# A change to a kernel

A Trainium2 kernel in Tile. Each change is traced through the code before it is run; then its result is given, and at the end why.

## The inputs

From the reference program:

~~~python
D_MODEL = 1024
BATCH = 1
SEQ = 512
DEPTH = 1
ATTN_HEADS = 8
ATTN_KV_HEADS = 2
ATTN_GROUP = ATTN_HEADS // ATTN_KV_HEADS
ATTN_HEAD_DIM = 64
ATTN_WIDTH = ATTN_HEADS * ATTN_HEAD_DIM
KV_WIDTH = ATTN_KV_HEADS * ATTN_HEAD_DIM
WINDOW = 128
ATTN_BLOCK = 128
HGRN_HEADS = 4
HGRN_DK = 128
HGRN_DV = 128
HGRN_WIDTH = HGRN_HEADS * HGRN_DK
HGRN_V_WIDTH = HGRN_HEADS * HGRN_DV
HGRN_CHUNK = 32
N_BRANCHES = 2
IN_WIDTH = ATTN_WIDTH + 2 * KV_WIDTH + 2 * HGRN_WIDTH + 2 * HGRN_V_WIDTH + N_BRANCHES * D_MODEL
PEER_HEADS = 8
PEER_N_KEYS = 128
PEER_N_EXPERTS = PEER_N_KEYS * PEER_N_KEYS
PEER_KEY_DIM = 128
PEER_TOPK = 16
PEER_TOKEN_BLOCK = 128
EPS = 1e-6
MASK_VALUE = -1e30
NSA_HEADS = 8
NSA_KV_GROUPS = 2
NSA_HPG = NSA_HEADS // NSA_KV_GROUPS
NSA_HEAD_DIM = 64
NSA_WIDTH = NSA_HEADS * NSA_HEAD_DIM
NSA_KV_WIDTH = NSA_KV_GROUPS * NSA_HEAD_DIM
CMP_BLOCK = 32
CMP_STRIDE = 16
CMP_HIDDEN = 128
SLC_BLOCK = 64
SLC_TOPK = 16
WINDOW_2 = 512
N_BRANCH = 3
MLA_HEADS = 8
def setup_inputs(seed=0):
    out = dict(first_inputs(seed))
    for name, value in second_inputs(seed + 1).items():
        if name != "x":
            out[name + "_2"] = value
    return out
def setup_inputs(seed=0):
    import zlib
    import numpy as np
    out = dict(_drawn_inputs(seed))
    spreads = {}
    factors = {'hgrn_lb_logits': 4.482,
     'hgrn_norm_g': 3.29,
     'norm_final_g': 2.875,
     'ada_b_2': 8.0,
     'norm_g_2': 8.0,
     'cmp_pos_2': 8.0,
     'cmp_k_w1_2': 6.258,
     'cmp_k_w2_2': 5.691,
     'q_norm_g_2': 8.0,
     'w_q_up_2': 2.933,
     'kv_norm_g_2': 8.0,
     'final_norm_g_2': 2.843}
    for name, (base, spread) in spreads.items():
        noise = np.random.default_rng([zlib.crc32(name.encode()), seed]).standard_normal(out[name].shape)
        drawn = base * np.exp(spread * noise) if base else spread * noise
        out[name] = __import__('jax').numpy.asarray(drawn.astype(out[name].dtype))
    for name, factor in factors.items():
        out[name] = (out[name] * factor).astype(out[name].dtype)
    return out
~~~

## The kernel

This version passes the check below. Parts that the changes do not touch are left out, as marked.

~~~python
import itertools
import math
from contextlib import ExitStack
import numpy as np
import concourse.bass as bass
import concourse.tile as tile
from concourse import mybir
from concourse._compat import with_exitstack
F32 = mybir.dt.float32
F32R = mybir.dt.float32r
BF = mybir.dt.bfloat16
I32 = mybir.dt.int32
# ... lines 13 to 17 left out
S = 512
D = 1024
NT = S // 128
# ... lines 21 to 25 left out
class Base:
# ... lines 27 to 31 left out
        self.flip, self.slot, self.slots = 0, -1, []
    def loads(self, ctx, bufs):
        self.wp = ctx.enter_context(self.tc.tile_pool(name="wp", bufs=bufs, reuse_waits="tile"))
    def splits(self, ctx, bufs, side=None):
# ... lines 36 to 49 left out
    def split(self, hi, lo, src, engine=None):
        self.nc.scalar.activation(hi, src, AF.Copy)
        (engine or self.nc.vector).tensor_tensor(lo, src, hi.bitcast(F32), op=OP.subtract)
# ... lines 53 to 55 left out
        raw = self.wp.tile([128, 1024], F32, name="raw")
        self.nc.sync.dma_start(raw[:, :n], src)
        return raw
    def parts(self, raw, n=1024, engine=None):
        self.slot = (self.slot + 1) % len(self.slots)
# ... lines 61 to 63 left out
        self.split(hi[:, :n], lo[:, :n], raw[:, :n], engine)
# ... lines 65 to 82 left out
    def proj_f(self, w, h, nk=KT, off=0, n=S):
# ... lines 84 to 154 left out
def block1(K):
    nc, tc, A = K.nc, K.tc, K.A
    x_v = A["x"].rearrange("(t p) d -> p t d", p=128)
    with ExitStack() as bctx:
        K.psum(bctx, mm=2, sc=2, tp=2, o=2)
        xt = K.xp.tile([128, NT, D], F32, name="x1")
        h = [K.hp.tile([128, KT, S], F32R, name="hT_hi"), K.hp.tile([128, KT, S], F32R, name="hT_lo")]
        W = A["w_in"]
        first = []
        ga = bctx.enter_context(tc.tile_pool(name="ga", bufs=1)).tile([128, KT, S], F32, name="ga")
        with tc.manual_schedule(), tc.tile_pool(name="nrm", bufs=1, reuse_waits="tile") as T0:
# ... lines 166 to 202 left out
            for tt in range(NT + 2):
# ... lines 204 to 212 left out
                if tt in (3, 4):
                    first.append(K.parts(raw.pop(0), engine=nc.gpsimd))
        P = bctx.enter_context(tc.tile_pool(name="b1", bufs=1))
        sinks = P.tile([128, 8], F32, name="sinks")
        nc.sync.dma_start(sinks, bcast(A["attn_sinks"]))
        gh_col = P.tile([128, 1], F32, name="gh_col")
        nc.sync.dma_start(gh_col, A["hgrn_norm_g"])
        lbl = P.tile([128, 2, 4], F32, name="lbl")
        csil = P.tile([128, D], F32, name="csil")
        nc.sync.dma_start(lbl, A["hgrn_lb_logits"])
        lm = P.tile([128, 4], F32, name="lm")
        le = P.tile([128, 2, 4], F32, name="le")
        lb = P.tile([128, 4], F32, name="lb")
        omlb = P.tile([128, 4], F32, name="omlb")
# ... lines 227 to 238 left out
        def to_tok(pool, dst, p):
            f = pool.tile([128, S], F32, name="ttk", bufs=1)
# ... lines 241 to 246 left out
        vh = P.tile([128, HG_H, NT, 128], F32, name="vh")
        qh = P.tile([128, HG_H, S], F32, name="qh")
        kh = P.tile([128, HG_H, S], F32, name="kh")
        hgs = P.tile([128, HG_H, S], F32, name="hgs")
        def fill_hgrn():
# ... lines 252 to 256 left out
            for hh in range(HG_H):
                to_tok(P, vh[:, hh], col_f())
                yield
            for hh in range(HG_H):
                K.copy(hgs[:, hh], col_f())
                yield
        actx = ExitStack()
        Q = actx.enter_context(tc.tile_pool(name="attn", bufs=1, reuse_waits="tile"))
        qT = Q.tile([128, 4, S], F32, name="qT")
        kT = Q.tile([128, S], F32, name="kT")
        av = Q.tile([128, NT, 128], F32, name="av")
        K.copy(kT, col_f())
        to_tok(P, av, col_f())
        for j in range(4):
            K.copy(qT[:, j], col_f())
        ya = [P.tile([128, 4, S], F32R, name="y_hi"), P.tile([128, 4, S], F32R, name="y_lo")]
        negm = P.tile([128, NT, 8], F32, name="negm")
        sums = P.tile([128, NT, 8], F32, name="sums")
        yo = Q.tile([128, NT, 512], F32, name="yo")
        class Pair:
            def __init__(self, tt, j, o):
                self.tt, self.j, self.o = tt, j, o
                self.k0 = max(tt - 1, 0)
                self.n = (tt + 1 - self.k0) * 128
                self.heads = [(i, j + 4 * i, slice(i * 64, (i + 1) * 64)) for i in range(2)]
            def scores(self):
                tt, n = self.tt, self.n
                sc = [K.bank("sc")[:, :n] for _ in range(2)]
                for i, hh, ps_ in self.heads:
                    nc.tensor.matmul(sc[i], qT[ps_, self.j, tt * 128:(tt + 1) * 128],
                                     kT[ps_, self.k0 * 128:(tt + 1) * 128], start=True, stop=False)
                for i, hh, ps_ in self.heads:
                    nc.tensor.matmul(sc[i], K.identb, abias[:, hh, 256 - n:], start=False, stop=True)
                m = Q.tile([128, 2], F32, name="sm_m", bufs=3)
                for i, hh, ps_ in self.heads:
                    nc.vector.tensor_reduce(m[:, i:i + 1], sc[i], axis=AX.X, op=OP.max)
                    nc.vector.tensor_scalar(m[:, i:i + 1], m[:, i:i + 1], 0.125, sinks[:, hh:hh + 1], op0=OP.mult, op1=OP.max)
                    nc.vector.tensor_scalar(negm[:, tt, hh:hh + 1], m[:, i:i + 1], -1.0, None, op0=OP.mult)
                self.p = [Q.tile([128, 256], F32, name="sm_p", bufs=2) for _ in range(2)]
                for i, hh, ps_ in self.heads:
                    nc.scalar.activation(self.p[i][:, :n], sc[i], AF.Exp, bias=negm[:, tt, hh:hh + 1], scale=0.125,
                                         accum_out=sums[:, tt, hh:hh + 1])
            def turn(self):
                self.pt = []
                for p in self.p:
                    tp = K.bank("tp")
                    for c in range(0, self.n, 128):
                        nc.tensor.transpose(tp[:, c:c + 128], p[:, c:c + 128], K.ident)
                    self.pt.append(Q.tile([128, 256], F32, name="sm_pt", bufs=4))
                    K.copy(self.pt[-1][:, :self.n], tp[:, :self.n])
            def values(self):
                for i, hh, ps_ in self.heads:
                    for c in range(self.n // 128):
                        nc.tensor.matmul(self.o[:, (2 * self.j + i) * 64:(2 * self.j + i + 1) * 64],
                                         self.pt[i][:, c * 128:(c + 1) * 128], av[:, self.k0 + c, ps_],
                                         start=c == 0, stop=(c + 1) * 128 == self.n)
                if self.j == 3:
                    finish(self.tt, self.o)
        def finish(tt, o):
            es = Q.tile([128, 8], F32, name="es", bufs=2)
            nc.vector.tensor_tensor(es, negm[:, tt], sinks, op=OP.add)
            nc.scalar.activation(es, es, AF.Exp)
            nc.vector.tensor_tensor(es, es, sums[:, tt], op=OP.add)
            nc.vector.reciprocal(es, es)
            nc.vector.tensor_tensor(yo[:, tt].rearrange("p (j g d) -> p g j d", g=2, d=64),
                                    o.rearrange("p (j g d) -> p g j d", g=2, d=64),
                                    es.rearrange("p (g j) -> p g j", g=2)[:, :, :, None].to_broadcast([128, 2, 4, 64]),
                                    op=OP.mult)
        def attention():
            last = None
            for tt in range(NT):
                o = K.bank("o")
                for j in range(4):
                    u = Pair(tt, j, o)
                    u.scores()
                    yield 2.0
                    u.turn()
                    if last:
                        last.values()
                    last = u
            last.values()
            for j in range(4):
                p = K.bank("tp")
                for tt in range(NT):
# ... lines 341 to 347 stand in the diff
        actx.close()
        gh = K.xp.tile([128, KT, S], F32, name="gh", tag="x1")
        WP = A["w_proj"]
        def fill_gates():
            ada = modulation(K, P, csil)
            for c in range(KT):
                K.copy(ga[:, c], col_f())
                yield
                next(ada)
            nc.scalar.activation(ga, ga, AF.Sigmoid)
            for c2 in range(4):
                w = K.granule(WP[c2])
                for cc in range(2):
                    c = c2 * 2 + cc
                    p = K.proj_f(w, ya, 4, cc * 512)
                    nc.vector.tensor_tensor(ga[:, c], ga[:, c], p, op=OP.mult)
                yield
                next(ada)
            for c in range(KT):
                K.copy(gh[:, c], col_f())
                yield
                next(ada)
            for _ in ada:
                pass
        hctx = ExitStack()
        T = hctx.enter_context(tc.tile_pool(name="hgrn", bufs=1, reuse_waits="tile"))
        NC = S // CH
        cmask = T.tile([128, 128], I32, name="bmask")
        nc.vector.memset(cmask, 0)
        for j in range(4):
            js = slice(j * CH, (j + 1) * CH)
            nc.vector.tensor_scalar(cmask[js, js], K.jp[js, js], 0.0, None, op0=OP.is_ge)
        scm = T.tile([128, NC, CH], F32, name="scm")
        nc.vector.memset(scm, 1.0)
        nc.vector.memset(scm[:, :, 0:1], 0.0)
        at = T.tile([128, NT, 128], F32, name="at")
        nc.vector.memset(at, 0.0)
        lf = T.tile([128, HG_H, S], F32, name="lf")
        nc.scalar.activation(lf, qh, AF.Sigmoid)
        nc.vector.tensor_tensor(qh, qh, lf, op=OP.mult)
        nc.scalar.activation(lf, hgs, AF.Sigmoid)
        nc.vector.tensor_tensor(hgs, hgs, lf, op=OP.mult)
        nc.scalar.activation(lf, kh, AF.Sigmoid)
        for hh in range(HG_H):
            nc.vector.tensor_scalar(lf[:, hh], lf[:, hh], omlb[:, hh:hh + 1], lb[:, hh:hh + 1],
                                    op0=OP.mult, op1=OP.add)
            nc.vector.tensor_scalar(kh[:, hh], lf[:, hh], -1.0, 1.0, op0=OP.mult, op1=OP.add)
        nc.scalar.activation(lf, lf, AF.Ln)
        def hgrn(yh):
            for hh in range(HG_H):
                b = T.tile([128, S], F32, name="b")
                nc.vector.tensor_tensor_scan(b, scm.rearrange("p a b -> p (a b)"), lf[:, hh], 0.0,
                                             op0=OP.mult, op1=OP.add)
                b3 = b.rearrange("p (c t) -> p c t", t=CH)
                blast = b3[:, :, CH - 1:CH]
                e = T.tile([128, S], F32, name="e", bufs=2)
                qd = T.tile([128, S], F32, name="qd")
                nc.scalar.activation(e, b, AF.Exp)
                nc.vector.tensor_tensor(qd, qh[:, hh], e, op=OP.mult)
                e = T.tile([128, S], F32, name="e", bufs=2)
                ki = T.tile([128, S], F32, name="ki")
                nc.scalar.activation(e, b, AF.Exp, scale=-1.0)
                nc.vector.tensor_tensor(ki, kh[:, hh], e, op=OP.mult)
                dec = T.tile([128, NC], F32, name="dec")
                nc.scalar.activation(dec, blast.rearrange("p c t -> p (c t)"), AF.Exp)
                e = T.tile([128, S], F32, name="e", bufs=2)
                nc.vector.tensor_tensor(e.rearrange("p (c t) -> p c t", t=CH), blast.to_broadcast([128, NC, CH]),
                                        b3, op=OP.subtract)
                nc.scalar.activation(e, e, AF.Exp)
                ke = T.tile([128, S], F32, name="ke")
                nc.vector.tensor_tensor(ke, kh[:, hh], e, op=OP.mult)
                yield 1.0
                p = K.bank("sc")
                for tt in range(NT):
                    ts = slice(tt * 128, (tt + 1) * 128)
                    nc.tensor.matmul(p[:, ts], ki[:, ts], qd[:, ts], start=True, stop=True)
                nc.vector.copy_predicated(at, cmask[:, None, :].to_broadcast([128, NT, 128]),
                                          p.rearrange("p (a b) -> p a b", b=128))
                p = K.bank("tp")
                for tt in range(NT):
                    ts = slice(tt * 128, (tt + 1) * 128)
                    nc.tensor.transpose(p[:, ts], ke[:, ts], K.ident)
                keT = T.tile([128, NT, 128], F32, name="keT")
                K.copy(keT.rearrange("p a b -> p (a b)"), p)
                yield 1.0
                st = T.tile([128, NC, 128], F32, name="st")
                nc.gpsimd.memset(st[:, 0], 0.0)
                ds = [K.bank("sc" if j < 2 else "tp") for j in range(4)]
                for c in range(NC - 1):
                    tt, j = divmod(c, 4)
                    js = slice(j * CH, (j + 1) * CH)
                    nc.tensor.matmul(ds[j][:, tt * 128:(tt + 1) * 128], keT[js, tt], vh[js, hh, tt], start=True, stop=True)
                for tt in range(NT):
                    for j in range(4):
                        c, cs = tt * 4 + j, slice(tt * 128, (tt + 1) * 128)
                        if c == 0:
                            nc.vector.tensor_copy(st[:, 1], ds[j][:, cs])
                        elif c + 1 < NC:
                            nc.vector.scalar_tensor_tensor(st[:, c + 1], st[:, c], dec[:, c:c + 1], ds[j][:, cs],
                                                           op0=OP.mult, op1=OP.add)
                yield 1.0
                o = K.bank("o")
                for tt in range(NT):
                    nc.tensor.matmul(o[:, tt * 128:(tt + 1) * 128], at[:, tt], vh[:, hh, tt], start=tt == 0, stop=False)
                for c in range(NC):
                    tt, j = divmod(c, 4)
                    nc.tensor.matmul(o[j * 32:(j + 1) * 32, tt * 128:(tt + 1) * 128], qd[:, c * CH:(c + 1) * CH], st[:, c],
                                     start=False, stop=c >= NC - 4, tile_position=(0, j * 32))
                o3 = o.rearrange("p (t v) -> p t v", v=128)
                sq = T.tile([128, NT, 128], F32, name="sq", tag="e", bufs=2)
                nc.scalar.activation(sq.rearrange("p a b -> p (a b)"), o, AF.Square)
                hss = T.tile([128, NT], F32, name="hss")
                nc.vector.tensor_reduce(hss, sq, axis=AX.X, op=OP.add)
                hr = T.tile([128, NT], F32, name="hr")
                K.rsqrt_mean(hr, hss, 128)
                y = T.tile([128, NT, 128], F32, name="y", tag="ki")
                nc.vector.tensor_tensor(y, o3, hr[:, :, None].to_broadcast([128, NT, 128]), op=OP.mult)
                yield 1.0
                p = K.bank("tp")
                for tt in range(NT):
                    nc.tensor.transpose(p[:, tt * 128:(tt + 1) * 128], y[:, tt], K.ident)
                f = T.tile([128, S], F32, name="yf", tag="e", bufs=2)
                nc.vector.scalar_tensor_tensor(f, p, gh_col, hgs[:, hh], op0=OP.mult, op1=OP.mult)
                K.split(yh[0][:, hh], yh[1][:, hh], f)
# ... lines 472 to 478 stand in the diff
        nc.scalar.activation(gh, gh, AF.Sigmoid)
        mh = [K.hp.tile([128, KT, S], F32R, name="hT_hi"), K.hp.tile([128, KT, S], F32R, name="hT_lo")]
        for c2 in range(4):
            w = K.granule(WP[4 + c2])
            for cc in range(2):
                c = c2 * 2 + cc
                p = K.proj_f(w, yh, 4, cc * 512)
                nc.vector.tensor_tensor(gh[:, c], gh[:, c], p, op=OP.mult)
                nc.gpsimd.tensor_tensor(gh[:, c], gh[:, c], ga[:, c], op=OP.add)
                K.split(mh[0][:, c], mh[1][:, c], gh[:, c])
        w_out = [K.granule(A["w_out"][g]) for g in range(2)]
        hctx.close()
    return mh, w_out
PH, PK, TOPK = 8, 128, 16
LENS = [TOPK // (i + 1) for i in range(TOPK)]
OFFS = [sum(LENS[:i]) for i in range(TOPK)]
NCAND = sum(LENS)
ND = 3
NDT = ND * 128
AHEAD = 42
USTEP = (1, 3, 5)
OHL = 2
FS = 4
FC = 26
FU = 40
PER_B, PER_C = (1.0, 1.5)
TAIL = 14
RATE = 2.7
GB = 4
UF, VF = 2, 2
OT = 8
GT = 32
GA = 4
SCRATCH = {"modrows": (3, D), "gates": (NDT // (GT), 128, PK, GT), "x1_spill": (S, D)}
def top16(K, pool, work, n, tag):
    nc = K.nc
    rest = [pool.tile([128, n], F32, name="rest_" + tag, bufs=len(work)) for _ in work]
    for vals, idx, src in work:
        nc.vector.max(out=vals[:, 0:8], in_=src)
    for (vals, idx, src), r in zip(work, rest):
        nc.vector.match_replace(out=r, in_to_replace=vals[:, 0:8], in_values=src, imm_value=-3.0e38)
    for vals, idx, src in work:
        nc.vector.max_index(out=idx[:, 0:8], in_max=vals[:, 0:8], in_values=src)
    for (vals, idx, src), r in zip(work, rest):
        nc.vector.max(out=vals[:, 8:16], in_=r)
    for (vals, idx, src), r in zip(work, rest):
        nc.vector.max_index(out=idx[:, 8:16], in_max=vals[:, 8:16], in_values=r)
def peer(K, mh, w_out):
    with ExitStack() as ctx:
        ctx.enter_context(K.tc.manual_schedule())
        return peer_body(K, mh, w_out, ctx)
def peer_body(K, mh, w_out, ctx):
    nc, tc, A = K.nc, K.tc, K.A
    K.psum(ctx, mm=4, tp=2, o=2)
    P = ctx.enter_context(tc.tile_pool(name="peer", bufs=1))
    idx0 = P.tile([128, PH * TOPK], I32, name="idx0")
    gate0 = P.tile([128, PH * TOPK], F32, name="gate0")
    act0 = P.tile([128, PH * TOPK], F32, name="act0")
    w0 = P.tile([128, PH * TOPK], F32, name="w0")
    sctx = ctx.enter_context(ExitStack())
    h0 = P.tile([128, D], F32, name="h0")
    x1d = A["x1_spill"].rearrange("(t p) d -> p t d", p=128)
    uctx = ctx.enter_context(ExitStack())
    U = uctx.enter_context(tc.tile_pool(name="usplit", bufs=2, reuse_waits="tile", side="right"))
    acts, up = {}, {}
    act0_ = P.tile([128, NDT], F32, name="act_0")
    def u_stream():
        raw, ws = {}, {}
        def fetch(a):
            if a < PK:
                raw[a] = K.fetch(A["peer_uT"][a])
        def split(a):
            if a >= PK or a in ws:
                return
            engine = nc.gpsimd if a < FC else None
            if a < FS:
                ws[a] = [U.tile([128, 1024], F32R, name="u" + n) for n in ("hi", "lo")]
                K.split(*ws[a], raw.pop(a), engine)
            else:
                ws[a] = K.parts(raw.pop(a), engine=engine)
# ... lines 559 to 587 left out
        K.slot = 1
# ... lines 589 to 639 left out
    with tc.tile_pool(name="route", bufs=1, reuse_waits="tile") as R:
# ... lines 641 to 650 left out
        If = R.tile([128, 2, PH, TOPK + 1], F32, name="If")
        nc.gpsimd.memset(If, 0.0)
        V = R.tile([128, NT, 2, PH, TOPK], F32, name="V")
        I = R.tile([128, NT, 2, PH, TOPK], U32, name="I")
# ... lines 655 to 661 left out
        for c in range(NQ + 2):
# ... lines 663 to 671 left out
            if c < NQ:
                qs[c] = RA.tile([128, S], F32, name="q", bufs=2)
# ... lines 674 to 683 left out
        slots = sctx.enter_context(tc.tile_pool(name="slots", bufs=1, reuse_waits="tile", side="right"))
# ... lines 685 to 712 left out
            at = RB.tile(kh, BF, name="at")
# ... lines 714 to 804 left out
        st = None
# ... lines 806 to 826 left out
    with tc.tile_pool(name="gbuild", bufs=1, reuse_waits="tile") as G:
# ... lines 828 to 868 left out
    def first_tile():
# ... lines 870 to 876 left out
        h2.extend([K.hp.tile([128, KT, S], F32R, name="hT_hi"), K.hp.tile([128, KT, S], F32R, name="hT_lo")])
        yield
        junk = E.tile([128, D], BF, name="junk", bufs=1)
        yield from norms_2(K, x[0], rows, E.tile([128, D], F32, name="gath", bufs=GB), junk, h2, 0, "o")
# ... lines 881 to 886 left out
    vraw, vw, wp = {}, {}, {}
# ... lines 888 to 1042 left out
def block2(K, x, h, wq, out):
    nc, tc, A = K.nc, K.tc, K.A
    with ExitStack() as ctx:
        K.psum(ctx, mm=2, sc=2, tp=2, o=2)
        P = ctx.enter_context(tc.tile_pool(name="b2", bufs=1, reuse_waits="tile"))
        gates = P.tile([128, NT, 24], F32, name="gates")
        has = P.tile([128, 1], F32, name="has")
        cm = P.tile([128, NT, NCMP], BF, name="cm")
        ci = P.tile([128, NCMP], F32, name="ci")
# ... lines 1052 to 1055 left out
        oN = P.tile([128, NT, 512], F32, name="oN")
        qn = P.tile([128, 4, S], F32, name="qn")
        kn = P.tile([128, 2, S], F32, name="kn")
        vn = P.tile([128, NT, 256], F32, name="vn")
        kcF = P.tile([128, 32], F32, name="kcF")
        vc = P.tile([128, 128], F32, name="vc")
# ... lines 1062 to 1069 left out
        with ExitStack() as c1:
            K.splits(c1, 6, "right")
            with tc.tile_pool(name="b2p", bufs=1, reuse_waits="tile", side="right") as T:
# ... lines 1073 to 1112 left out
        T = actx.enter_context(tc.tile_pool(name="att2", bufs=1, reuse_waits="tile"))
# ... lines 1114 to 1277 left out
            mt = late["T"].tile([128, 4, 128], F32, name="mt", bufs=2)
# ... lines 1279 to 1289 left out
        def latents(T, tmp):
# ... lines 1291 to 1297 left out
            lat = late["lat"] = [T.tile([128, 3, S], F32R, name="lat_hi"), T.tile([128, 3, S], F32R, name="lat_lo")]
            p = yield from proj_steps(next(ws), 56)
            g = tmp.tile([128, S], F32, name="sq", bufs=4)
# ... lines 1301 to 1303 left out
            for k in range(3):
# ... lines 1305 to 1320 left out
                sqs.append(tmp.tile([128, S], F32, name="sq", bufs=4))
# ... lines 1322 to 1336 left out
        def blocks():
            with tc.tile_pool(name="cmp", bufs=1, reuse_waits="tile", side="right") as T:
# ... lines 1339 to 1443 left out
            junk = late["T"].tile([128, D], BF, name="sqj")
# ... lines 1445 to 1464 left out
                    t = late["T"].tile([128, 512], F32, name="mt", bufs=2)
# ... lines 1466 to 1490 left out
        def fill():
            with ExitStack() as r:
                R = r.enter_context(tc.tile_pool(name="mla", bufs=1, reuse_waits="tile", side="right"))
                with tc.tile_pool(name="sqs", bufs=1, reuse_waits="tile", side="right") as tmp:
# ... lines 1495 to 1497 left out
                late["heads"] = [M.tile([96, MLA_H, S], F32, name=n) for n in ("kF", "qF")]
                late["heads"].append(M.tile([128, NT, 512], F32, name="vm"))
                late["z"] = [M.tile([128, 4, S], F32, name="z0")]
                yield from gates_z(late["z"][0], 0)
                yield from heads(R)
            late["T"] = Z = ctx.enter_context(tc.tile_pool(name="b2z", bufs=1, reuse_waits="tile", side="right"))
            late["z"].append(Z.tile([128, 4, S], F32, name="z1"))
# ... lines 1505 to 1509 left out
            late["m"] = [K.hp.tile([128, KT, S], F32R, name="hT_hi"), K.hp.tile([128, KT, S], F32R, name="hT_lo")]
# ... lines 1511 to 1604 left out
def kernel(**inputs):
# ... lines 1606 to 1612 left out
    out = nc.dram_tensor("out_0_dram", (S, D), F32, kind="ExternalOutput").ap()
# ... lines 1614 to 1618 left out
    return r.results[0]["out_0_dram"].reshape(1, S, D)
~~~

## The check

Each version is built for the chip and then run in the instruction-level simulator with its race detector on. The run must end, and the outputs must be finite and agree with the reference within bounds. A version can fail by a data race, a semaphore race, a deadlock, NaN or inf, wrong values, a read of memory that it has not written, or a refusal by the build. The simulator fills memory that was never written with NaN and refuses most reads of bytes that still belong to an earlier tile. Tile gives a tile its slot at its first write; tiles of one tag take their slots in the order in which the code first writes them, while other ready work may be reordered; a deadlock over slots is found when the kernel is built. The race detector takes semaphore waits and drains, with what follows from them, as order. Queue order serves between TensorE's matmuls and transposes, except in the row-tile case below; on another engine it does not order a compute instruction's write after an earlier compute instruction's read, whatever the distance. It also counts as data races, when nothing orders them, two engines on one PSUM bank and 32-partition quadrant, reads included; two matmuls from different row tiles of one tiling mode into one bank and quadrant; and two Pool instructions in which different Q7 cores both read or both write the same 16 partitions, the cores being counted from each operand's start partition. A wait on an engine's compute instruction covers its earlier compute instructions. Most reads of SBUF or PSUM bytes last written under another tensor's name are refused, padding included.

## Change 1, to the kernel above

~~~diff
--- before.py
+++ after.py
@@ -341,7 +341,7 @@
                     nc.tensor.transpose(p[:, tt * 128:(tt + 1) * 128], yo[:, tt, j * 128:(j + 1) * 128], K.ident)
                 K.split(ya[0][:, j], ya[1][:, j], p)
         fill = fill_hgrn()
-        with tc.manual_schedule(engines={nc.tensor.engine}):
+        with tc.manual_schedule():
             weave(attention(), fill, 2.0)
             for _ in fill:
                 pass
@@ -472,7 +472,7 @@
                 yield 1.0
         yh = [T.tile([128, 4, S], F32R, name="yh_hi"), P.tile([128, 4, S], F32R, name="yh_lo", tag="y_lo")]
         fill = fill_gates()
-        if True:
+        with tc.manual_schedule():
             weave(hgrn(yh), fill, 1.0)
             for _ in fill:
                 pass
~~~

### Trace

1. Hunk 1: `tc.manual_schedule(engines={nc.tensor.engine})` becomes `tc.manual_schedule()` around `weave(attention(), fill, 2.0)`. It touches tags sm_m, sm_p, sm_pt, es, ttk and banks mm, sc, tp, o.
   Hunk 2: `if True:` becomes `with tc.manual_schedule():` around `weave(hgrn(yh), fill, 1.0)`. It touches tags e, ki, b, qd, ke, keT, st, at, y_lo and the same banks. No shape, index, operand or engine changes. What changes is the freedom to reorder: queues keep the code's order on the tensor engine before, and on every engine after (hunk 1), and from full freedom to every engine (hunk 2).

2. Hunk 1, scores. Does any tile's first write come before the last read of the slot's previous owner? sm_p has bufs=2 and each unit takes two. Unit 0 writes them in `scores()`, and `u.turn()` transposes them before unit 1's `scores()`. A middle unit (tt=2, j=1) and the last (tt=3, j=3) repeat that. The two sc banks are read by the same unit's Exp. sm_m has bufs=3 with one per unit, and its readers are in that unit. All these reads precede the reuse.

3. Hunk 1, sm_pt with bufs=4. Turn 0 takes slots 0 and 1; turn 1 takes 2 and 3, then `last.values()` reads 0 and 1; turn 2 takes 0 and 1 after that read. Unit 15 is read by the final `last.values()`. The o bank of tt=0 is finished during the turn of tt=1, j=0; the o bank of tt=2 is first written later still. es is consumed inside `finish`. The fill's ttk body is left out; its single slot is filled and transposed inside one `to_tok` call as far as the calls show. Hunk 1 shows no backward wait.

4. Hunk 2, tag e with bufs=2. In head 0 the order is e(1), read by qd; e(2), read by ki; e(3), read by ke; sq, read by hss; yf, read by `K.split`. Each third owner comes after the first owner's reader. Tag ki: `y` takes the slot after the score matmuls read ki, and head 1's ki comes after the transposes of y. b, qd, ke, keT and st are read before the next head writes them. These close on emission order.

5. Hunk 2, tag y_lo. The diff context has `P.tile([128, 4, S], F32R, name="yh_lo", tag="y_lo")`; the earlier `P.tile([128, 4, S], F32R, name="y_lo")` is ya[1]. P is `tile_pool(name="b1", bufs=1)`, so the two share one slot. Is ya[1] fully read before yh[1]'s first write? That write is `K.split(yh[0][:, hh], yh[1][:, hh], f)` at hh=0, whose lo part is a vector `tensor_tensor`. It stands after four yields of `hgrn`.

6. ya[1]'s readers are `p = K.proj_f(w, ya, 4, cc * 512)` in `fill_gates`, for c2=0..3, cc=0..1: eight projections. They stand after eight `K.copy(ga[:, c], col_f())` steps with a yield each. The body of `weave` is left out. The numbers suggest one fill step per yield of 1.0: the fill has 8+4+8 = 20 yields, and hgrn has 4 heads by 5 yields = 20. On that count the first yh[1] write follows fill step 4, whereas the last ya read is in step 12.

7. Could TensorE run ahead and perform those eight projections while VectorE waits? Each result is read by `nc.vector.tensor_tensor(ga[:, c], ga[:, c], p, op=OP.mult)`, which is queued on VectorE behind the waiting split. The mm tag has two banks (`mm=2`), so at most two projections can stay unevacuated; the third needs a bank that VectorE frees. The Trainium skill's PSUM page calls the VectorE queue strict FIFO, so the multiplication cannot pass the split. The split needs the slot's release, the release needs projection eight, projection eight needs the multiplications, and these stand behind the split. The cycle is closed.

8. Did the former form avoid it? With `if True:` there was no manual order: the ready gate copies and products could go ahead of the head-0 split, so ya[1] would be released. The remaining tag in hunk 2, x1 for gh, is first written in the last eight fill steps, after the xt work of the earlier phase; it adds nothing.

9. Weighing: the engines and operands are unchanged, so no new race or illegal operand appears. Hunk 1 keeps its slots in order. The y_lo cycle is met on every schedule the second block permits, given the step rate of step 6. The forecast is a deadlock over the y_lo slot, found while the kernel is built.

Verdict before the run: it deadlocks (chance of passing: 4 in 100).

### Result

The version deadlocked.

~~~text
DeadlockException: Deadlock detected!
Tile st_2284 (needed by I-2285, InstMemset from kernel.py::434) is waiting for a slot of tag 'st' (without tag= or offset=, a tile's tag is its name) of pool 'hgrn' (bufs=1); all of that tag's slots are held by st_1987.
Tile raw_1952 (needed by I-1953, InstDMACopy from kernel.py::57) is waiting for a slot of tag 'raw' (without tag= or offset=, a tile's tag is its name) of pool 'wp' (bufs=4); all of that tag's slots are held by raw_1852, raw_1855, raw_1904, raw_1907.
Tile yh_lo_1591 (needed by I-1851, InstTensorTensor from kernel.py::52) is waiting for a slot of tag 'y_lo' of pool 'b1' (bufs=1); all of that tag's slots are held by y_lo_476.
If the tiles on a line above must be live at the same time, raise bufs= for their tag or give some of them another tag.
  line 1616, in kernel: with tile.TileContext(nc) as tc:
~~~

## Trying a fix

Steps 5 to 7 found it: I-1851 is the head-0 low split into yh_lo_1591, and y_lo_476 is ya[1], awaiting projections queued behind it. The two need separate slots; tag x1 lies idle between xt and gh, so ya[1] fits there without adding a slot.

~~~diff
--- before.py
+++ after.py
@@ -270,5 +270,5 @@
         for j in range(4):
             K.copy(qT[:, j], col_f())
-        ya = [P.tile([128, 4, S], F32R, name="y_hi"), P.tile([128, 4, S], F32R, name="y_lo")]
+        ya = [P.tile([128, 4, S], F32R, name="y_hi"), K.xp.tile([128, 4, S], F32R, name="y_lo", tag="x1")]
         negm = P.tile([128, NT, 8], F32, name="negm")
         sums = P.tile([128, NT, 8], F32, name="sums")
~~~

yh_lo now owns y_lo alone, so the head-0 split waits on no projection that reads `ya`. On x1 the first writes run xt, ya[1], gh; the eighth projection stands before the first gh copy. The 8 KiB tile fits the 16 KiB slot, leaving the space total unchanged. The risk is a left-out late read of xt, or another cycle over raw or a PSUM bank that this one hid; both seem less likely than a pass. Chance of passing: 80 in 100.

The patched version passed the check.

The run confirms the cure: with `ya[1]` on tag `x1`, the check passes and every engine keeps its manual order in both blocks; the patched version was not run on a chip. The given-up freedom is that `gh` cannot be first written until the last projection has read `ya[1]`, which the code's order already gives. The first write of `ya[1]`, in turn, waits for the last use of `xt`. That `x1` lies idle rests on left-out reads of `xt`, and that the tag has one slot rests on the left-out opening of `K.xp`. The try is wrong to call the projections queued behind the split: they run on TensorE, and what is queued behind it on VectorE is the multiplications that read their results. No second place shows. Neither hunk was tested alone.

## Why change 1 failed

The rule comes from the code and the message together: in a pool with one slot per tag, a later tile's first write waits for the earlier tile's last reader, so under a full manual order that reader must not depend on work that an engine's order places behind the write. Before the change, `if True:` left VectorE work free to be placed ahead of the waiting split, and the same shared tag passed.

On a chip. The build stops while the instructions are being ordered, so no program exists and nothing reaches a chip.

The trace in hindsight. The forecast was right. Steps 5 to 7 decided it: one slot, its early writer, and later TensorE readers that depend on VectorE work placed behind that writer. The counts hold: four yields precede head 0's split, five per head give 20, and 8+4+8 is 20.

Step 7 is false in its ground, "strict FIFO, so the multiplication cannot pass the split": that queue property held before the change too; the imposed code order is what stops the scheduler. Its third-bank argument assumes that `proj_f`, whose body is not printed, takes mm banks; the message names no bank and shows a stall at `raw`, with four slots. `K.parts` passes a `raw` tile to `split`, whose low part is VectorE work unless another engine is named, so the blocked split can hold up those slots too. Step 8 is false in calling x1 "the remaining tag in hunk 2": the trace overlooked tag `raw` of pool `wp`, on which a later weight fetch waits. Its reading of `x1` as free until the last eight fill steps agrees with the patched version, which passed on it.

Step 6 guessed the unseen body of `weave`, and step 3 rested on the unseen `to_tok` body. The patched version keeps hunk 1 whole and passed, so the attention tags and banks closed under that order.

To carry over. When a change fixes the order of every engine in a block, check each tag whose slots are reused: the readers that free a slot must not depend, through data, slots or an engine's order, on work placed behind the new tile's first write. A reader that stands later in the code on another engine is safe if it needs neither that write nor anything placed behind it.
